# A change to a kernel

A Trainium2 kernel in Tile. Each change is traced through the code before it is run; then its result is given, and at the end why.

## The inputs

From the reference program:

~~~python
D_MODEL = 1024
BATCH = 1
SEQ = 1024
DEPTH = 1
MEM_LEN = 256
MIX_WIDTH = D_MODEL // 2
N_BRANCH = 4
GDN_HEADS = 4
GDN_HEAD_DIM = MIX_WIDTH // GDN_HEADS
GDN_CHUNK = 64
GDN_CONV = 4
S5_GROUP = 16
S5_GROUPS = MIX_WIDTH // S5_GROUP
S5_STATE = 64
LRU_BLOCKS = 8
LRU_BLOCK = MIX_WIDTH // LRU_BLOCKS
LRU_CONV = 4
LRU_C = 8.0
SC_CONV = 3
XA_HEADS = 4
XA_HEAD_DIM = D_MODEL // XA_HEADS
D_FF = 128 * ((8 * D_MODEL // 3 + 127) // 128)
FFN_CONV = 3
EPS = 1e-6
IN_SIZES = (3 * MIX_WIDTH, MIX_WIDTH, 2 * GDN_HEADS, 2 * GDN_HEADS, MIX_WIDTH, MIX_WIDTH, MIX_WIDTH,
            MIX_WIDTH, MIX_WIDTH, MIX_WIDTH, N_BRANCH * D_MODEL)
IN_WIDTH = sum(IN_SIZES)
kernel_name = "hybrid_parallel_gated_bidir_encoder"
~~~

The reference program's inputs, by name, type and shape:

~~~text
x: float32 [1, 1024, 1024]
mem: float32 [1, 256, 1024]
mix_norm: float32 [1, 1024]
w_in: float32 [1, 1024, 9232]
gdn_conv: float32 [1, 4, 1536]
gdn_a_log: float32 [1, 2, 4]
gdn_dt_bias: float32 [1, 2, 4]
gdn_out_norm: float32 [1, 128]
s5_lambda_re: float32 [1, 2, 32, 64]
s5_lambda_im: float32 [1, 2, 32, 64]
s5_log_step: float32 [1, 2, 32]
s5_b_re: float32 [1, 2, 32, 64, 16]
s5_b_im: float32 [1, 2, 32, 64, 16]
s5_c_re: float32 [1, 2, 32, 16, 64]
s5_c_im: float32 [1, 2, 32, 16, 64]
s5_d: float32 [1, 512]
s5_glu_w: float32 [1, 512, 512]
s5_glu_b: float32 [1, 512]
lru_conv_w: float32 [1, 4, 512]
lru_conv_b: float32 [1, 512]
lru_gate_a_w: float32 [1, 2, 8, 64, 64]
lru_gate_a_b: float32 [1, 2, 512]
lru_gate_x_w: float32 [1, 2, 8, 64, 64]
lru_gate_x_b: float32 [1, 2, 512]
lru_lambda: float32 [1, 2, 512]
sc_conv: float32 [1, 3, 512]
w_branch: float32 [1, 4, 512, 1024]
w_mix_out: float32 [1, 1024, 1024]
xa_norm: float32 [1, 1024]
xa_mem_norm: float32 [1, 1024]
xa_w_q: float32 [1, 1024, 1024]
xa_w_kv: float32 [1, 1024, 2048]
xa_w_o: float32 [1, 1024, 1024]
ffn_norm: float32 [1, 1024]
ffn_w_up: float32 [1, 1024, 5632]
ffn_conv_w: float32 [1, 3, 5632]
ffn_conv_b: float32 [1, 5632]
ffn_w_down: float32 [1, 2816, 1024]
final_norm: float32 [1024]
~~~

## The kernel

This version passes the check below. Parts that the changes do not touch are left out, as marked.

~~~python
import math
from contextlib import ExitStack
from functools import partial
import numpy as np
import concourse.bass as bass
import concourse.tile as tile
from concourse import mybir
from concourse._compat import with_exitstack
F32 = mybir.dt.float32
F32R = mybir.dt.float32r
AF = mybir.ActivationFunctionType
ALU = mybir.AluOpType
# ... lines 13 to 15 left out
P = 128
S = 1024
D = 1024
KD = 8
NFF = 22
EPS = 1e-6
ADD, SUB, MUL, MAX, MIN = ALU.add, ALU.subtract, ALU.mult, ALU.max, ALU.min
# ... lines 23 to 35 left out
def _consts():
    r = np.arange(P)
    m, c = r[:, None], r[None, :]
    o = {"ident": m == c, "trif": m <= c, "trib": m >= c}
    o = {k: v.astype(np.float32) for k, v in o.items()}
    o["ntrif"], o["ntrib"] = -o["trif"], -o["trib"]
    o["negf"] = np.where(m <= c, 0.0, -1e30)
    o["negb"] = np.where(m >= c, 0.0, -1e30)
    off = []
    for d in range(2):
        a, b = (m, c) if d == 0 else (c, m)
        off.append((a // 64 == b // 64) & (a // 32 % 2 == 1) & (b // 32 % 2 == 0))
    o["off"] = np.concatenate(off, 1)
    c32 = np.arange(32)[None, :]
    o["ma"] = np.concatenate([m % 32 < c32, m % 32 > c32], 1)
    o["i32"] = m % 32 == c32
    o["half"] = np.concatenate([m // 32 % 2 == 0, m // 32 % 2 == 1], 1)
    return np.concatenate([np.asarray(o[n], np.float32).reshape(P, w) for n, w in _CST], 1)
# ... lines 54 to 56 left out
def _layout(i):
    f = lambda n: np.asarray(i[n])
    cols = lambda v: v.reshape(-1, P).T
    taps = lambda w: w.reshape(w.shape[0], -1, P).transpose(2, 1, 0).reshape(P, -1)
    rep = lambda v: np.broadcast_to(v.reshape(1, -1), (P, v.size))
    dp = lambda v: v.transpose(0, 2, 1).reshape(P, -1)
    v = {
# ... lines 64 to 66 left out
        "sconv": taps(f("sc_conv")[0]), "fconv": taps(f("ffn_conv_w")[0]), "fconvb": cols(f("ffn_conv_b")[0]),
        "glub": cols(f("s5_glu_b")[0]), "lab": cols(f("lru_gate_a_b")[0]), "lxb": cols(f("lru_gate_x_b")[0]),
        "llam": cols(f("lru_lambda")[0]), "alog": rep(f("gdn_a_log")[0]), "dtb": rep(f("gdn_dt_bias")[0]),
        "s5d": np.tile(f("s5_d")[0].reshape(32, 16).T, (8, 1)), "lre": dp(f("s5_lambda_re")[0]),
        "lim": dp(f("s5_lambda_im")[0]), "lst": np.repeat(f("s5_log_step")[0], 64, axis=0),
    }
    lst = f("s5_log_step")[0]
    v["lst"] = np.broadcast_to(lst[:, None, :], (2, 64, 32)).reshape(P, 32)
    w = f("w_in")[0]
    wm = np.concatenate([w[:, :2048], w[:, 2064:]], 1)
    lw = np.zeros((P, 4, 2, 2, P), np.float32)
# ... lines 78 to 82 left out
    sb = lambda n: f(n)[0].transpose(0, 2, 1, 3).reshape(P, 512)
    sc = lambda n: f(n)[0].transpose(0, 3, 1, 2).reshape(P, 512)
    rows = lambda x: x.reshape(-1, 8, P).transpose(2, 1, 0)
    a = {
        "x": rows(f("x")[0]), "mem": rows(f("mem")[0]), "vec": np.concatenate([v[n] for n, _ in _VEC], 1),
        "cst": _consts(), "wi": _blocks(wm), "wba": w[:, 2048:2064].reshape(8, P, 16).transpose(1, 0, 2),
        "s5p": np.stack([sb("s5_b_re"), sb("s5_b_im"), sc("s5_c_re"), sc("s5_c_im")], 1),
        "wglu": _blocks(f("s5_glu_w")[0]), "lw": lw.transpose(1, 0, 2, 3, 4),
        "wbr": np.stack([_blocks(f("w_branch")[0, m]) for m in range(4)]),
# ... lines 92 to 94 left out
    return {k: np.ascontiguousarray(x, dtype=np.float32) for k, x in a.items()}
QKV, Z, S5U, LX, LG, SB, SC, SX, GT = 0, 12, 16, 20, 24, 28, 32, 36, 40
class _K:
    def __init__(self, ctx, tc, a):
        self.tc, self.nc, self.a = tc, tc.nc, a
        nc = self.nc
        pool = lambda **k: ctx.enter_context(tc.tile_pool(**k))
        self.const = pool(name="const", bufs=1)
        self.wp = pool(name="wp", bufs=3)
        self.dram = pool(name="dram", bufs=1, space=DRAM)
        self.pp = pool(name="pp", bufs=2, space=PSUM)
        self.sm = pool(name="sm", bufs=4, space=PSUM)
# ... lines 107 to 115 left out
        self.th = self.dram.tile([32, P, S], F32, name="thd")
        self.yd = self.dram.tile([4, 4, P, S], F32, name="yd")
        self.lo = "pool"
    def v(self, name, i=0, n=1):
        o = _OFF[name] + i
        return self.vec[:, o:o + n]
    def split(self, hi, lo, src, eng=None):
        self.nc.scalar.activation(hi, src, AF.Copy)
        e = self.nc.gpsimd if (eng or self.lo) == "pool" else self.nc.vector
        e.tensor_tensor(lo, src, hi.bitcast(F32), SUB)
    def weights(self, src, kt=8, pool=None, step=4):
        pool = pool or self.wp
        def part(k, n):
            raw = pool.tile([P, step, P], F32, name="wr")[:, :n]
            wh = pool.tile([P, step, P], F32R, name="wh")[:, :n]
            wl = pool.tile([P, step, P], F32R, name="wl")[:, :n]
            self.nc.sync.dma_start(raw, src[:, k:k + n])
            self.split(wh, wl, raw)
            return wh, wl
        return [(lambda k=k: part(k, min(step, kt - k))) for k in range(0, kt, step)]
    def mm3(self, ps, parts, rh, rl, n=S):
        step = min(n, 512)
        nb = len(parts)
        k = -1
        for b, part in enumerate(parts):
            wh, wl = part()
            m = wh.shape[1]
            for i in range(m):
                k += 1
                for j, (w, r) in enumerate(((wh, rh), (wh, rl), (wl, rh))):
# ... lines 146 to 148 left out
                    if not last:
                        yield True
    def proj(self, src, rh, rl, kt=8, n=S, **kw):
        ps = self.pp.tile([P, S], F32, name="pp")[:, :n]
        yield from self.mm3(ps, self.weights(src, kt, **kw), rh, rl, n=n)
        return ps
    def run(self, gen):
        while True:
            try:
                next(gen)
            except StopIteration as e:
                return e.value
    def stt(self, out, in0, s, in1, op0, op1):
        self.nc.vector.scalar_tensor_tensor(out, in0, s, in1, op0, op1)
    def tt(self, out, a, b, op, eng=None):
        (eng or self.nc.vector).tensor_tensor(out, a, b, op)
    def ts(self, out, a, s1, s2, op0, op1=None, eng=None):
        e = eng or self.nc.vector
        if op1 is None:
            e.tensor_scalar(out, a, s1, None, op0)
        else:
            e.tensor_scalar(out, a, s1, s2, op0, op1)
    def conv(self, out, src, taps, left, bias=0.0):
        n = out.shape[-1]
        self.nc.scalar.activation(out, src, AF.Identity, bias=bias, scale=taps[:, left:left + 1])
        for j in range(taps.shape[-1]):
            s = j - left
            if s < 0:
                self.stt(out[:, -s:], src[:, :n + s], taps[:, j:j + 1], out[:, -s:], MUL, ADD)
            elif s > 0:
                self.stt(out[:, :n - s], src[:, s:], taps[:, j:j + 1], out[:, :n - s], MUL, ADD)
    def rows(self, pool, col, nt, gp=False):
        dg = pool.tile([P, 8, P], F32, name="dg", bufs=1)[:, :nt]
        self.tt(dg, self.ident.unsqueeze(1).to_broadcast([P, nt, P]), col.unsqueeze(2).to_broadcast([P, nt, P]), MUL,
# ... lines 183 to 185 left out
        for o in range(0, nt * P, 512):
# ... lines 187 to 189 left out
            out.append(ps)
# ... lines 191 to 196 left out
    def rstd(self, pool, ss, scale, eps):
        n = ss.shape[-1]
        r = pool.tile([P, 8], F32, name="rstd")[:, :n]
        self.ts(r, ss, scale, eps, MUL, ADD)
        self.nc.gpsimd.tensor_tensor(r, r, self.mhalf[:, :n], ALU.pow)
        return r
    def sumsq(self, pool, x, n, accs):
        if not accs:
            acc = pool.tile([P, S], F32, name="sqa", bufs=1)[:, :n]
            self.nc.scalar.activation(acc, x, AF.Square)
            accs.append(acc)
# ... lines 208 to 211 left out
    def normed(self, pool, xs, acc, gain, hh, hl):
        r = self.rstd(pool, self.colsum(acc, 8), 1.0 / D, EPS)
        yield
        ps = self.rows(pool, r, 8)
        for k in range(KD):
            t = pool.tile([P, S], F32, name="hn")
            for i, p in enumerate(ps):
                c = slice(512 * i, 512 * i + 512)
                self.stt(t[:, c], xs(k)[:, c], self.v(gain, k), p, MUL, MUL)
            self.split(hh[:, k], hl[:, k], t, "dve")
        yield
# ... lines 223 to 225 left out
    def gained(self, pool, x, j, gain, hh, hl, accs):
        self.nc.scalar.activation(hh[:, j], x, AF.Copy, scale=self.v(gain, j))
        self.stt(hl[:, j], x, self.v(gain, j), hh[:, j].bitcast(F32), MUL, SUB)
        self.sumsq(pool, x, x.shape[-1], accs)
    def rrow(self, pool, keep, acc, n=S):
        r = self.rstd(pool, self.colsum(acc, n // P), 1.0 / D, EPS)
        yield
# ... lines 233 to 235 left out
        yield out
class Fill:
    def __init__(self):
        self.queue, self.mid = [], False
    def add(self, *gens):
        self.queue += gens
    def step(self):
        while self.queue:
            try:
                self.mid = next(self.queue[0])
                return True
            except StopIteration:
                self.queue.pop(0)
# ... lines 249 to 254 left out
    def flush(self):
        while self.mid:
            self.step()
    def drain(self):
        while self.step():
            pass
class SPhase:
    def __init__(self, K, ctx, hh, hl, fill):
        self.K, self.nc, self.tc, self.fill = K, K.nc, K.tc, fill
        self.hh, self.hl = hh, hl
        self.pool = ctx.enter_context(K.tc.tile_pool(name="sp", bufs=1))
        self.ring = ctx.enter_context(K.tc.tile_pool(name="spr", bufs=1))
    def parts(self, *boxes):
        at = []
        def part(w):
            if not at or at[-1] + w > S:
                at.append(0)
                self.box = self.big(boxes[len(at) - 1])
            at[-1] += w
            return self.box[:, at[-1] - w:at[-1]]
        return part
    def big(self, n):
        return self.ring.tile([P, S], F32, name=n)
    def project(self, blk):
        return self.K.proj(self.K.a["wi"][blk], self.hh, self.hl)
# ... lines 280 to 299 stand in the diff
        self.sp = softplus(K, self.parts("hf"), K.v("llam", 0, 8), -1.0)
        self.c4, self.c2n, self.hba, self.hbx = t("c4"), t("c2n"), t("hba"), t("hbx")
        K.ts(self.c4, self.sp, 2.0, None, MUL)
        K.ts(self.c2n, self.sp, -4.0, None, MUL)
        K.ts(self.hba, K.v("lab", 0, 8), 0.5, None, MUL)
        K.ts(self.hbx, K.v("lxb", 0, 8), 0.5, None, MUL)
    def lru(self, j):
        K, nc = self.K, self.nc
        lw = self.ring.tile([P, 2, 2, P], F32, name="lw")
        nc.sync.dma_start(lw, K.a["lw"][j])
        xc = self.big("xc")
        K.conv(xc, (yield from self.project(LX + j)), K.v("lconv", 4 * j, 4), 2, K.v("lconvb", j))
        yield False
        pg = yield from self.project(LG + j)
        gl = self.big("gl")
        nc.scalar.activation(gl, pg, AF.Gelu_apprx_tanh)
        yield False
        hs = []
        for d in range(2):
            i = 4 * d + j
            tg = []
            for k, b in ((0, self.hba), (1, self.hbx)):
                ps = K.pp.tile([P, S], F32, name="pp")
                for o in (0, 512):
# ... lines 324 to 335 stand in the diff
            K.ts(a, a, -1.0, 1.0, MUL, ADD)
            nc.scalar.activation(t2, t2, AF.Sqrt)
# ... lines 338 to 344 stand in the diff
        K.tt(hs[0], hs[0], hs[1], ADD)
        K.stt(hs[0], hs[0], 0.5, gl, MUL, MUL)
        nc.sync.dma_start(K.yd[2, j], hs[0])
# ... lines 348 to 357 stand in the diff
        self.apb = [self.pool.tile([P, G, 8], F32, name=f"apb{i}") for i in range(2)]
        self.apc = [self.pool.tile([P, G, 8], F32, name=f"apc{i}") for i in range(2)]
        self.a8r, self.a8i = [self.pool.tile([P, 64], F32, name=f"a8{i}") for i in range(2)]
# ... lines 361 to 445 stand in the diff
                              u[16 * g:16 * g + 16].rearrange("p (t c) -> p t c", c=P))
    def cmul(self, ap, x, y, o, tmps):
        K = self.K
        v = lambda q: q[:, 64 * o:64 * o + 64].rearrange("p (g j) -> p g j", j=16).unsqueeze(2).to_broadcast([P, 4, 8, 16])
        a = [z[:, 4 * o:4 * o + 4].unsqueeze(3).to_broadcast([P, 4, 8, 16]) for z in ap]
        x, y = v(x), v(y)
        for i, (t, p, q) in enumerate(zip(tmps, (a[0], a[1], a[0], a[1]), (x, y, y, x))):
            K.tt(t, p, q, MUL, self.nc.gpsimd if i % 2 else None)
    def tmps(self):
        return [self.ring.tile([P, 4, 8, 16], F32, name=f"cm{i}") for i in range(4)]
    def load_u(self, o):
        u = self.ring.tile([P, 4, P], F32, name="u", bufs=2)
        self.nc.sync.dma_start(u, self.ub[4 * o:4 * o + 4].rearrange("g t j c -> (t j) g c"))
        return u
    def s5_in(self):
        K, nc, fill = self.K, self.nc, self.fill
        s5 = self.s5
        late = []
        for o in range(8):
            t = self.tmps()
            self.cmul(self.apb, s5[:, 0], s5[:, 1], o, t)
            wb = [self.ring.tile([P, 4, 8, 16], F32, name=f"wb{d}") for d in range(2)]
            lo, hi = slice(0, 64), slice(64, P)
            for i, op in ((0, SUB), (1, ADD)):
                K.tt(t[2 * i], t[2 * i], t[2 * i + 1], op)
                r = (lo, hi)[i]
                nc.scalar.activation(wb[0][r], t[2 * i][lo], AF.Copy)
                nc.vector.tensor_copy(wb[1][r], t[2 * i][hi])
            u = self.load_u(o)
            wt = []
            for i in range(2):
                ps = K.sm.tile([P, 4, P], F32, name="sm")
                for g in range(4):
                    nc.tensor.transpose(ps[:, g], t[2 * i][:, g], K.ident)
                wt.append(self.ring.tile([P, 4, P], F32, name=f"wt{i}"))
                nc.scalar.activation(wt[i], ps, AF.Copy)
            L = self.ring.tile([P, 4, 256], F32, name="L")[0:16, :, 0:240]
            for q in range(2):
                pl = K.sm.tile([P, 512], F32, name="sm")[0:16, 0:480].rearrange("p (g n) -> p g n", g=2)
                for g2 in range(2):
                    g = 2 * q + g2
                    c0 = 64 * o + 16 * g
                    cf, cb = [x[:, c0:c0 + 16] for x in self.cd]
                    nc.tensor.matmul(pl[:, g2, 0:P], cf, wb[0][:, g], start=True, stop=False)
                    nc.tensor.matmul(pl[:, g2, P - 16:P], cb, wb[1][:, g, 0], start=False, stop=True)
                    nc.tensor.matmul(pl[:, g2, P:240], cb, wb[1][:, g, 1:8], start=True, stop=True)
                nc.scalar.activation(L[:, 2 * q:2 * q + 2], pl, AF.Copy)
            tT = self.ring.tile([P, 4, P], F32, name="tT", bufs=2)
            for k in range(8):
                nc.sync.dma_start(tT[16 * k:16 * k + 16], L[:, :, (7 - k) * 16:(7 - k) * 16 + P])
            for i in range(2):
                pv = K.sm.tile([P, 4, P], F32, name="sm")
                for g in range(4):
                    nc.tensor.matmul(pv[:, g], wt[i][:, g], u[:, g], start=True, stop=True)
# ... lines 500 to 505 left out
            late.append((o, tT))
            if o:
                self.s5_turn(*late.pop(0))
            fill(4)
        fill(8)
        self.s5_turn(*late.pop(0))
    def s5_turn(self, o, tT):
        K, nc = self.K, self.nc
# ... lines 514 to 516 left out
        tt = self.ring.tile([P, 4, P], F32, name="tt")
        nc.scalar.activation(tt, ps, AF.Copy)
        nc.sync.dma_start(self.tb[o], tt)
    def s5_c(self):
        K, nc = self.K, self.nc
        self.cd = [self.pool.tile([P, 512], F32, name=f"cd{d}") for d in range(2)]
        for d, c in enumerate(self.cd):
            r = slice(64 * d, 64 * d + 64)
            nc.scalar.activation(c[0:64], self.s5[r, 2], AF.Copy)
            K.ts(c[64:P], self.s5[r, 3], -1.0, None, MUL)
    def s5_scan(self):
# ... lines 528 to 530 left out
        for c in range(1, P):
            h = H[:, c - 1]
            sw = h.rearrange("p (r g) -> p r g", r=2)[:, ::-1]
            eng.tensor_tensor(t1[0], self.a8r, h, MUL)
            eng.tensor_tensor(t1[1].rearrange("p (r g) -> p r g", r=2),
                              self.a8i.rearrange("p (r g) -> p r g", r=2), sw, MUL)
            eng.tensor_tensor(t1[0], t1[0], t1[1], ADD)
            eng.tensor_tensor(H[:, c], H[:, c], t1[0], ADD)
    def s5_out(self, o):
        K, nc, H, s5 = self.K, self.nc, self.H, self.s5
        t = self.tmps()
        self.cmul(self.apc, s5[:, 2], s5[:, 3], o, t)
        ct = [self.ring.tile([P, 4, P], F32, name=f"wt{i}") for i in range(2)]
        f = lambda x: x.rearrange("p g t j -> p g (t j)")
        K.tt(ct[0], f(t[0]), f(t[1]), SUB)
        K.stt(ct[1], f(t[2]), -1.0, f(t[3]), MUL, SUB)
        u = self.load_u(o)
        tt = self.ring.tile([P, 4, P], F32, name="tT", bufs=2)
        nc.sync.dma_start(tt, self.tb[o])
        E = self.ring.tile([P, 2, 4, P], F32, name="L")
        nc.gpsimd.memset(E[0:64, :, :, 0:1], 0.0)
        nc.gpsimd.memset(E[64:P, :, :, P - 1:P], 0.0)
        for i in range(2):
            h = H[:, :, 32 * i + 4 * o:32 * i + 4 * o + 4].rearrange("p c g -> p g c")
            nc.scalar.activation(E[0:64, i, :, 1:P], h[0:64, :, 0:P - 1], AF.Copy)
            nc.vector.tensor_copy(E[64:P, i, :, 0:P - 1], h[64:P, :, P - 2::-1])
        ps = K.sm.tile([P, 4, P], F32, name="sm")
        for g in range(4):
            nc.tensor.matmul(ps[:, g], tt[:, g], u[:, g], start=True, stop=False)
            nc.tensor.matmul(ps[:, g], ct[0][:, g], E[:, 0, g], start=False, stop=False)
            nc.tensor.matmul(ps[:, g], ct[1][:, g], E[:, 1, g], start=False, stop=True)
        y = self.ring.tile([P, 4, P], F32, name="tt")
        for g in range(4):
            K.stt(y[:, g], u[:, g], K.v("s5d", 4 * o + g), ps[:, g], MUL, ADD)
        nc.scalar.activation(y, y, AF.Gelu_apprx_tanh)
        for t in range(8):
            nc.sync.dma_start(self.zb[4 * o:4 * o + 4, :, t].rearrange("g j c -> j g c"), y[16 * t:16 * t + 16])
    def s5_glu(self):
        K, nc = self.K, self.nc
# ... lines 570 to 583 stand in the diff
            K.stt(y.rearrange("p (c t) -> p t c", t=8), v(th), 1.0, v(r), ADD, MUL)
            nc.sync.dma_start(K.yd[1, k], y)
LN2H = 0.693145751953125
LN2L = math.log(2.0) - LN2H
def exact_exp(K, part, out, x):
    k, r, q = [part(x.shape[-1]) for _ in range(3)]
    K.ts(k, x, 1.0 / math.log(2.0), 12582912.0, MUL, ADD)
    K.ts(k, k, -12582912.0, None, ADD)
    K.stt(r, k, -LN2H, x, MUL, ADD)
    K.stt(r, k, -LN2L, r, MUL, ADD)
    K.ts(q, r, 1.0 / 5040, 1.0 / 720, MUL, ADD)
    for c in (120, 24, 6, 2, 1, 1):
        K.tt(q, q, r, MUL)
        K.ts(q, q, 1.0 / c, None, ADD)
    K.nc.vector.memset(r, 2.0)
    K.nc.gpsimd.tensor_tensor(k, r, k, ALU.pow)
    K.tt(out, q, k, MUL)
def softplus(K, part, x, sign):
    nc = K.nc
    z, w, w2, r, o = [part(x.shape[-1]) for _ in range(5)]
    K.stt(z, x, -1.0, x, MUL, MAX)
    K.ts(z, z, -1.0, None, MUL)
    exact_exp(K, part, z, z)
    K.ts(w, z, 2.0, None, ADD)
    nc.vector.reciprocal(w, w)
    K.tt(w, w, z, MUL)
    K.tt(w2, w, w, MUL)
    K.ts(r, w2, 1.0 / 17, 1.0 / 15, MUL, ADD)
    for k in (13, 11, 9, 7, 5, 3, 1):
        K.tt(r, r, w2, MUL)
        K.ts(r, r, 1.0 / k, None, ADD)
    K.tt(r, r, w, MUL)
    K.ts(o, x, sign, 0.0, MUL, MAX)
    K.stt(o, r, 2.0, o, MUL, ADD)
    return o
class Scalars:
    def __init__(self, K, ctx):
        self.K = K
        self.c = ctx.enter_context(K.tc.tile_pool(name="gs", bufs=1))
        self.t = lambda n, dt=F32: self.c.tile([P, 2, 4, 8], dt, name=f"g_{n}")
    def run(self, hh, hl, part):
        K, nc, t = self.K, self.K.nc, self.t
        tri = part(2 * P)
        nc.sync.dma_start(tri, K.a["cst"][:, P:3 * P])
        w = part(P).rearrange("p (a b) -> p a b", a=8)
        nc.sync.dma_start(w, K.a["wba"])
        wh = self.c.tile([P, 8, 16], F32R, name="wbah")
# ... lines 631 to 633 left out
        yield from K.mm3(ps, [lambda: (wh, wl)], hh, hl)
        row = part(S)[0:16]
        nc.scalar.activation(row, ps, AF.Copy)
        yield False
# ... lines 638 to 640 left out
        yield False
        pv = pt.rearrange("p t (b u) -> p b u t", b=2)
        f = lambda x: x.rearrange("p d h t -> p (d h) t")
        s4 = lambda: part(64).rearrange("p (d h t) -> p d h t", d=2, h=4)
        beta, g, x, gam = t("beta"), s4(), s4(), s4()
        nc.scalar.activation(f(beta), pv[:, 0], AF.Tanh, scale=0.5)
        K.ts(beta, beta, 0.5, 0.5, MUL, ADD)
        K.tt(f(x), pv[:, 1], K.v("dtb", 0, 8).unsqueeze(2).to_broadcast([P, 8, 8]), ADD)
        s = softplus(K, part, x.rearrange("p d h t -> p (d h t)"), 1.0)
        ea = part(8)
        exact_exp(K, part, ea, K.v("alog", 0, 8))
        K.ts(ea, ea, -1.0, None, MUL)
        K.tt(f(g), s.rearrange("p (u t) -> p u t", t=8), ea.unsqueeze(2).to_broadcast([P, 8, 8]), MUL)
        yield False
# ... lines 655 to 660 left out
        egn, kd, gl, eg, ngam = [t(n) for n in ("egn", "kd", "glast", "eg", "ngam")]
        nc.vector.tensor_copy(dn(gam), pg[:, 0])
        K.ts(ngam, gam, -1.0, None, MUL)
        gh, gl_ = t("gh", F32R), t("gl", F32R)
        nc.vector.tensor_copy(gh, gam)
        K.tt(gl_, gam, gh.bitcast(F32), SUB)
        K.tt(dn(kd), pg[:, 1], dn(gam), SUB)
        nc.scalar.activation(kd, kd, AF.Exp)
        K.tt(kd, kd, beta, MUL)
        nc.scalar.activation(dn(gl), pg[:, 1], AF.Exp)
        nc.scalar.activation(eg, gam, AF.Exp)
        K.ts(egn, eg, -1.0, None, MUL)
        self.beta, self.gh, self.gl_, self.egn, self.kd, self.glast, self.eg = beta, gh, gl_, egn, kd, gl, eg
        self.ngam = ngam
        yield False
class GPhase:
    def __init__(self, K, ctx, hh, hl, fill, sc):
        self.K, self.nc, self.tc, self.fill = K, K.nc, K.tc, fill
# ... lines 679 to 682 left out
        pool = lambda n, b: ctx.enter_context(K.tc.tile_pool(name=n, bufs=b))
# ... lines 684 to 708 left out
    def silu2(self, blk, ps, out=None):
        K, nc = self.K, self.nc
        c, th = self.w(0), self.w(1)
        K.conv(c, ps, K.v("gconv", 4 * blk, 4), 2)
        nc.scalar.activation(th, c, AF.Tanh, scale=0.5)
        o = c if out is None else out.rearrange("p a b -> p (a b)")
        K.stt(o, th, 1.0, c, ADD, MUL)
# ... lines 716 to 720 left out
    def power(self, name, ss, scale, eps):
        K = self.K
        r = self.r.tile([P, 8], F32, name=name)
        if isinstance(eps, float):
            K.ts(r, ss, scale, eps, MUL, ADD)
        else:
            K.stt(r, ss, scale, eps, MUL, ADD)
# ... lines 728 to 730 left out
        K, nc = self.K, self.nc
# ... lines 732 to 738 left out
    def keys(self, x, out):
        K, nc = self.K, self.nc
# ... lines 741 to 743 left out
        for q in range(2):
            ps = K.sm.tile([P, 4, P], F32, name="sm")
            pss.append(ps)
            for i in range(4):
                nc.tensor.transpose(ps[:, i], x[:, 4 * q + i], K.ident)
            sq = self.t3("w1")[:, 0:4]
# ... lines 750 to 752 left out
        for q in range(2):
            c = slice(4 * q, 4 * q + 4)
            K.tt(out[:, c], pss[q], r[:, c].unsqueeze(2).to_broadcast([P, 4, P]), MUL)
    def gram(self, a, b, name):
        K, nc = self.K, self.nc
# ... lines 758 to 764 left out
    def heads(self):
        K, nc, fill = self.K, self.nc, self.fill
        half = lambda gen, n: [next(gen) for _ in range(n)]
# ... lines 768 to 770 left out
        for h in range(4):
# ... lines 772 to 774 left out
            pq = K.run(self.proj(QKV + h))
# ... lines 776 to 778 left out
            q = self.silu2(h, pq, qT)
# ... lines 780 to 784 left out
            G = self.gram(kT, kT, "G")
            QK = self.gram(kT, qT, "QK")
            E, PT = self.E, self.t3("PT", u=16)
            self.PT = PT
            for d in range(2):
                c = slice(8 * d, 8 * d + 8)
                K.tt(PT[:, c], E[:, c], QK, MUL)
                for i in range(8):
                    u = 8 * d + i
                    K.stt(E[:, u], E[:, u], self.beta[:, d, h, i:i + 1], G[:, i], MUL, MUL)
# ... lines 795 to 799 left out
            K.ts(qs, ssq, 512 * EPS, 2048 * EPS * EPS, MUL, ADD)
# ... lines 801 to 803 left out
            fill(6)
# ... lines 805 to 808 left out
            K.stt(zs, zs, 1.0, pz, ADD, MUL)
            if h < 3:
                fill(58)
                raw = self.t3("kraw").rearrange("p a b -> p (a b)")
                nc.scalar.activation(raw, K.run(self.proj(QKV + 5 + h)), AF.Copy)
            else:
                fill(82)
# ... lines 816 to 822 left out
            fill.flush()
        fill(12)
# ... lines 825 to 832 left out
    def decays(self, h):
        K, nc = self.K, self.nc
        E = self.E = self.t3("E", u=16)
# ... lines 836 to 846 left out
    def natural(self):
        K, nc, E = self.K, self.nc, self.E
# ... lines 849 to 854 left out
    def base(self):
        K, nc, E = self.K, self.nc, self.E
# ... lines 857 to 875 left out
    def merge(self):
        K, nc, fill = self.K, self.nc, self.fill
        E, Bn, hf, Y, sm = self.E, self.Bn, self.half, self.Y, self.sm16
# ... lines 879 to 917 left out
        u0, u1, c0, c1 = slice(0, 8), slice(8, 16), slice(0, 32), slice(32, 64)
# ... lines 919 to 933 left out
    def chain(self, h):
        K, nc, fill = self.K, self.nc, self.fill
# ... lines 936 to 939 left out
        add = lambda: None
        mm = lambda out, a, b: nc.tensor.matmul(out, a, b, start=True, stop=True)
        for step in range(8):
            cs = (step, 7 - step)
# ... lines 944 to 947 left out
            if step:
                for d, c in enumerate(cs):
                    mm(pa[:, d], self.kT[:, c], St[d])
                pb = bank()
                for d, c in enumerate(cs):
                    mm(pb[:, d], self.qT[:, c], St[d])
            elif step < 7:
                pb = bank()
# ... lines 956 to 984 left out
            add = partial(self.outcome, h, step, cs, pb, pc, seen)
# ... lines 986 to 989 left out
        K, nc, o = self.K, self.nc, self.o
# ... lines 991 to 1003 left out
        K, nc, o = self.K, self.nc, self.o
# ... lines 1005 to 1012 left out
        K, nc, o, zs = self.K, self.nc, self.o, self.zs
# ... lines 1014 to 1023 left out
    K.nc.scalar.activation(t, ps, AF.Tanh, scale=0.5)
    K.nc.sync.dma_start(K.th[i], t)
    yield False
def branches(K, big):
    nc, tc = K.nc, K.tc
    mg = big.tile([P, 2, KD, S], F32R, name="big")
    with tc.tile_pool(name="br", bufs=1) as p, tc.tile_pool(name="brr", bufs=2) as r:
        acc = p.tile([P, KD, S], F32, name="acc")
        for n, m in enumerate((1, 2, 3, 0)):
            y = r.tile([P, 2, 4, S], F32R, name="yhl")
            sc = 0.25 if m < 2 else 0.5
            for k in range(4):
                raw = r.tile([P, S], F32, name="yraw")
                nc.sync.dma_start(raw, K.yd[m, k])
                nc.scalar.activation(y[:, 0, k], raw, AF.Copy, scale=sc)
                K.stt(y[:, 1, k], raw, sc, y[:, 0, k].bitcast(F32), MUL, SUB)
            for j in range(KD):
                th = r.tile([P, S], F32, name="thi")
                nc.sync.dma_start(th, K.th[8 * m + j])
                ps = K.run(K.proj(K.a["wbr"][m, j], y[:, 0], y[:, 1], 4))
                a = acc[:, j]
                if n == 0:
                    K.stt(a, th, 1.0, ps, ADD, MUL)
                else:
                    K.stt(th, th, 1.0, ps, ADD, MUL)
                    K.tt(a, a, th, ADD)
# ... lines 1050 to 1052 left out
def mem_kv(K, norm):
    nc, tc, a = K.nc, K.tc, K.a
    M = 256
    K.kvd = K.dram.tile([16, P, M], F32, name="kvd")
    with tc.tile_pool(name="kv", bufs=1) as p, tc.tile_pool(name="kvr", bufs=2) as r, \
            tc.tile_pool(name="kvw", bufs=5) as w:
# ... lines 1059 to 1065 left out
        for i in range(16):
            g = K.proj(a["wkv"][i], hm[:, 0], hm[:, 1], n=M, pool=w)
            if i < 2:
                for _ in range(18):
                    next(g)
                row = next(rr)
            if i in (1, 5, 8):
                next(norm)
            late.append((i, K.run(g)))
            while late and row is not None:
                j, ps = late.pop(0)
# ... lines 1077 to 1079 left out
def memory(K, p):
    nc = K.nc
    M = 256
    kT = p.tile([P, 2, KD, M], F32R, name="kT")
    vt = p.tile([P, 2, 2, D], F32R, name="vt")
    for i in range(KD):
        t = p.tile([P, M], F32, name="kvl", bufs=2)
        nc.sync.dma_start(t, K.kvd[i])
        K.split(kT[:, 0, i], kT[:, 1, i], t, "dve")
    for i in range(KD):
        t = p.tile([P, M], F32, name="kvl", bufs=2)
# ... lines 1091 to 1096 left out
        K.tt(vt[:, 1, :, c], ps, vt[:, 0, :, c].bitcast(F32), SUB)
    return kT, vt
def queries(K, xr, hx, qt, acc, ahead):
    rr = K.rrow(xr, xr, acc)
    row = None
    for i in range(KD):
# ... lines 1103 to 1105 left out
        if i == 0:
            for _ in range(14):
                next(g)
            next(rr)
        ps = K.run(g)
        if i == 0:
            row = next(rr)
        t = xr.tile([P, S], F32, name="hn")
# ... lines 1114 to 1116 left out
def scores(K, p, qt, kT, n):
    nc = K.nc
    M = 256
# ... lines 1120 to 1126 left out
    st = p.tile([P, 4], F32, name="st", bufs=4)
    nc.vector.reduce_max(st[:, 0:1], ps, axis=AX.X)
    K.ts(st[:, 1:2], st[:, 0:1], -0.0625, None, MUL)
    e = p.tile([P, M], F32, name="pe", bufs=4)
    nc.scalar.activation(e, ps, AF.Exp, bias=st[:, 1:2], scale=0.0625, accum_out=st[:, 2:3])
    nc.vector.reciprocal(st[:, 3:4], st[:, 2:3])
    K.ts(e, e, st[:, 3:4], None, MUL)
    return e
AHEAD = 3
def attend(K, p, pe, qt, ot, kT, vt, es):
    nc = K.nc
    M = 256
    def weigh(e, pt, t):
        pq = K.sm.tile([P, 512], F32, name="sm")[:, :M].rearrange("p (b c) -> p b c", b=2)
        for b in range(2):
            nc.tensor.transpose(pq[:, b], e[:, b * P:b * P + P], K.ident)
        c = slice(t % 4 * P, t % 4 * P + P)
        nc.scalar.activation(pt[:, 0, :, c], pq, AF.Copy)
        K.tt(pt[:, 1, :, c], pq, pt[:, 0, :, c].bitcast(F32), SUB)
    def values(h, q, pt):
        for k in range(2):
# ... lines 1148 to 1153 left out
            K.tt(ot[:, 1, d, c], ps, ot[:, 0, d, c].bitcast(F32), SUB)
            yield
    pv = []
    for n in range(AHEAD, len(UNITS) + AHEAD):
        if n < len(UNITS):
            es[n] = scores(K, pe, qt, kT, n)
        for v in list(pv):
            if next(v, 0) == 0:
                pv.remove(v)
        m = n - AHEAD
        h, t = UNITS[m]
        if t % 4 == 0:
            pt = p.tile([P, 2, 2, 512], F32R, name="pt", bufs=2)
        weigh(es.pop(m), pt, t)
        if t % 4 == 3:
            pv.append(values(h, t // 4, pt))
# ... lines 1170 to 1172 left out
def ffn(K, X, hf, acc, xr, out):
    nc, tc, a = K.nc, K.tc, K.a
    groups = [(4 * i, min(4, NFF - 4 * i)) for i in range((NFF + 3) // 4)]
    with tc.tile_pool(name="ff", bufs=2) as r:
        rr = K.rrow(xr, xr, acc)
        row = []
        def up(f0, n):
            gs = []
            for i in range(n):
                f = f0 + i
                c = [r.tile([P, S], F32, name=f"c{b}", bufs=1) for b in range(2)]
                for b in range(2):
                    fb = f + NFF * b
                    g = K.proj(a["wup"][fb], hf[:, 0], hf[:, 1])
                    if not row:
                        for _ in range(14):
                            next(g)
                        next(rr)
                    ps = K.run(g)
                    if not row:
                        row.append(next(rr))
                    t = r.tile([P, S], F32, name="ut")
                    K.tt(t, ps, row[0], MUL)
                    K.conv(c[b], t, K.v("fconv", 3 * fb, 3), 1, K.v("fconvb", fb))
                nc.scalar.activation(c[0], c[0], AF.Silu)
                K.tt(c[0], c[0], c[1], MUL)
                g = r.tile([P, 2, S], F32R, name="g", bufs=7)
                K.split(g[:, 0], g[:, 1], c[0], "dve")
                gs.append(g)
# ... lines 1202 to 1212 left out
        def part(f0, n, gs, step, c, early):
            acc = sq = None
            for j in range(KD):
                wh, wl = K.weights(a["wdn"][j][:, f0:f0 + n], n)[0]()
                ps = K.pp.tile([P, S], F32, name="pp")[:, :512]
                for i, g in enumerate(gs):
                    for k, (w, x) in enumerate(((wh, 0), (wh, 1), (wl, 0))):
                        nc.tensor.matmul(ps, w[:, i], g[:, x, c], start=i == 0 and k == 0, stop=i == n - 1 and k == 2)
                K.tt(X[:, j, c], X[:, j, c], ps, ADD)
                if j > 1:
                    K.tt(acc, acc, sq, ADD)
                sq = xr.tile([P, S], F32, name="hn")[:, :512] if j else xr.tile([P, S], F32, name="sqa")[:, :512]
                nc.scalar.activation(sq, X[:, j, c], AF.Square)
                acc = acc if j else sq
                if j in step:
                    yield
            K.tt(acc, acc, sq, ADD)
            yield
            r = K.rstd(xr, K.colsum(acc, 4), 1.0 / D, EPS)
            yield
            row = K.rows(xr, r, 4, early)[0]
            if early:
                rs = xr.tile([P, S], F32, name="rrow")[:, :512]
                nc.scalar.activation(rs, row, AF.Copy)
                row = rs
            for j in range(KD):
                if early:
                    nc.scalar.activation(X[:, j, c], X[:, j, c], AF.Copy, scale=K.v("finn", j))
                    nc.gpsimd.tensor_tensor(X[:, j, c], X[:, j, c], row, MUL)
                else:
                    K.stt(X[:, j, c], X[:, j, c], K.v("finn", j), row, MUL, MUL)
                nc.sync.dma_start(out[:, j, c], X[:, j, c])
            yield
# ... lines 1246 to 1252 left out
        one, two = [part(f0, n, gs, (1, 5) if q else (), slice(512 * q, 512 * q + 512), not q) for q in range(2)]
        with tc.manual_schedule(engines={mybir.EngineType.DVE}):
            for g in (one, two, one, two, one, two, two, two):
                next(g)
@with_exitstack
def tile_trunk(ctx, tc, a, out):
    ctx.enter_context(tc.manual_schedule(engines={mybir.EngineType.PE}))
    K = _K(ctx, tc, a)
    nc = tc.nc
    big = ctx.enter_context(tc.tile_pool(name="big", bufs=1))
    h = big.tile([P, 2, KD, S], F32R, name="big")
    hh, hl = h[:, 0], h[:, 1]
    with tc.tile_pool(name="xin", bufs=2) as xp:
        X = xp.tile([P, KD, S], F32, name="X", bufs=1)
        def norm():
            acc = []
            for k in range(KD):
                nc.sync.dma_start(X[:, k], a["x"][:, k])
                K.sumsq(xp, X[:, k], S, acc)
            yield
            yield from K.normed(xp, lambda k: X[:, k], acc[0], "mixn", hh, hl)
        mem_kv(K, norm())
    K.lo = "dve"
    fill = Fill()
    with tc.tile_pool(name="tho", bufs=1) as tp, ExitStack() as gs:
        gates = [gate_tile(K, tp, i, hh, hl) for i in range(32)]
        sc = Scalars(K, gs)
        with ExitStack() as c:
# ... lines 1281 to 1287 stand in the diff
            s.lru_prep()
            for j in range(4):
                s.s5_u(j)
            s.s5_in()
            waits = [12, 12, 46, 0]
            for go in sc.run(hh, hl, s.parts("xc", "gl", "hf")):
                if not go:
                    fill(waits.pop(0))
            fill(310)
            for o in range(8):
                s.s5_out(o)
                fill(12)
            fill(48)
            s.s5_glu()
            fill.drain()
        K.lo = "pool"
        fill.add(*gates[6:])
        with ExitStack() as c:
            g = GPhase(K, c, hh, hl, fill, sc)
            g.heads()
            fill.drain()
    mg = branches(K, big)
    x1d = K.dram.tile([KD, P, S], F32, name="x1d")
    right = ExitStack()
    with tc.tile_pool(name="bq", bufs=1) as bq:
        with tc.tile_pool(name="at", bufs=1) as at:
            with tc.tile_pool(name="xr", bufs=1) as xr:
                hx = bq.tile([P, 2, KD, S], F32R, name="bigq")
                acc = []
                with tc.tile_pool(name="x1", bufs=1) as xp:
                    for j in range(KD):
# ... lines 1319 to 1321 left out
                        K.residual(xr, x, ps, j, "xan", hx[:, 0], hx[:, 1], acc)
                        nc.sync.dma_start(x1d[j], x)
                kT, vt = memory(K, at)
                qt = big.tile([P, 2, KD, S], F32R, name="big")
                es = {}
                queries(K, xr, hx, qt, acc[0], lambda: es.update({n: scores(K, at, qt, kT, n) for n in range(AHEAD)}))
            with tc.tile_pool(name="att", bufs=1) as p:
                ot = bq.tile([P, 2, KD, S], F32R, name="bigq")
                attend(K, p, at, qt, ot, kT, vt, es)
        xr = right.enter_context(tc.tile_pool(name="xr2", bufs=1, side="right"))
        X = xr.tile([P, KD, S], F32, name="X")
        hf = big.tile([P, 2, KD, S], F32R, name="big")
        acc = []
        for j in range(KD):
            nc.sync.dma_start(X[:, j], x1d[j])
            ps = K.run(K.proj(a["wo"][j], ot[:, 0], ot[:, 1]))
            K.residual(xr, X[:, j], ps, j, "ffnn", hf[:, 0], hf[:, 1], acc)
    ffn(K, X, hf, acc[0], xr, out)
    right.close()
def kernel(**inputs):
# ... lines 1342 to 1351 left out
    y = np.asarray(r.results[0]["out"])
    return np.ascontiguousarray(y.transpose(2, 1, 0).reshape(1, S, D))
~~~

## The check

Each version is built for the chip and then run in the instruction-level simulator with its race detector on. The run must end, and the outputs must be finite and agree with the reference within bounds. A version can fail by a data race, a semaphore race, a deadlock, NaN or inf, wrong values, a read of memory that it has not written, or a refusal by the build. The simulator fills memory that was never written with NaN and refuses most reads of bytes that still belong to an earlier tile. Tile gives a tile its slot at its first write; tiles of one tag take their slots in the order in which the code first writes them, while other ready work may be reordered; a deadlock over slots is found when the kernel is built.

## Change 1, to the kernel above

~~~diff
--- before.py
+++ after.py
@@ -280,20 +280,31 @@
     def short_conv(self, j):
         K, nc = self.K, self.nc
         pc = yield from self.project(SC + j)
-        c = self.big("w0")
+        c = self.big("sa")
         nc.scalar.activation(c, pc, AF.Copy)
         yield False
         px = yield from self.project(SX + j)
-        cx = self.big("w1")
-        K.tt(cx, px, c, MUL)
-        cv = self.big("w2")
-        K.conv(cv, cx, K.v("sconv", 3 * j, 3), 1)
+        K.tt(c, px, c, MUL)
+        cv = self.big("sb")
+        K.conv(cv, c, K.v("sconv", 3 * j, 3), 1)
         yield False
         pb = yield from self.project(SB + j)
-        y = self.big("w3")
-        K.tt(y, pb, cv, MUL)
-        nc.sync.dma_start(K.yd[3, j], y)
+        K.tt(cv, pb, cv, MUL)
+        nc.sync.dma_start(K.yd[3, j], cv)
         yield False
+    def pair(self, j):
+        gens = [self.lru(j), self.short_conv(j)]
+        n = 0
+        while gens:
+            g = gens[0 if n < 2 else n % len(gens)]
+            n += 1
+            try:
+                more = True
+                while more:
+                    more = next(g)
+                    yield more
+            except StopIteration:
+                gens.remove(g)
     def lru_prep(self):
         K, nc = self.K, self.nc
         t = lambda n, w=8: self.pool.tile([P, w], F32, name=n)
@@ -324,12 +335,12 @@
                     nc.tensor.matmul(ps[:, o:o + 512], lw[:, k, d], xc[:, o:o + 512], start=True, stop=True)
                     if o == 0:
                         yield True
-                t = self.big(f"w{k}")
+                t = self.big(("la", "li")[k])
                 nc.scalar.activation(t, ps, AF.Tanh, bias=b[:, i:i + 1], scale=0.5)
                 tg.append(t)
                 yield False
             thr, thi = tg
-            a, t2 = self.big("w2"), self.big("w3")
+            a, t2 = thr, self.big("lt")
             nc.scalar.activation(t2, thr, AF.Tanh, bias=self.c4[:, i:i + 1], scale=self.c4[:, i:i + 1])
             nc.scalar.activation(a, thr, AF.Exp, bias=self.c2n[:, i:i + 1], scale=self.c2n[:, i:i + 1])
             K.stt(a, a, 1.0, t2, ADD, MUL)
@@ -338,7 +349,7 @@
             K.stt(t2, a, 1.0, t2, ADD, MUL)
             K.stt(thi, thi, 1.0, xc, ADD, MUL)
             K.tt(thi, thi, t2, MUL)
-            h = self.big("hf") if d == 0 else self.big("w0")
+            h = self.big("hf") if d == 0 else t2
             r = (lambda x: x) if d == 0 else (lambda x: x[:, ::-1])
             nc.vector.tensor_tensor_scan(r(h), r(a), r(thi), 0.0, MUL, ADD)
             hs.append(h)
@@ -348,10 +359,8 @@
     def s5_prep(self):
         K, nc, tc = self.K, self.nc, self.tc
         G = 32
-        N = [0]
-        def t(w=G):
-            N[0] += 1
-            return tmp.tile([P, w], F32, name=f"s5t{N[0]}")
+        part = self.parts("xc", "gl")
+        t = lambda n=G: part(n)
         s5 = self.s5 = self.pool.tile([P, 4, 512], F32, name="s5p")
         nc.sync.dma_start(s5, K.a["s5p"])
         H = self.H = self.pool.tile([P, P, 64], F32, name="H")
@@ -361,85 +370,84 @@
         ub = self.ub = K.dram.tile([32, 8, 16, P], F32, name="ubuf")
         self.tb = K.dram.tile([8, P, 4, P], F32, name="tbuf")
         self.zb = K.dram.tile([32, 16, 8, P], F32, name="zbuf")
-        with tc.tile_pool(name="s5tmp", bufs=1) as tmp:
-            st, lr, th, mag = t(), t(), t(), t()
-            box = [t(), t(), t()]
-            def part(w):
-                box.append(box.pop(0))
-                return box[-1]
-            li = K.v("lim", 0, G)
-            exact_exp(K, part, st, K.v("lst", 0, G))
-            K.ts(lr, K.v("lre", 0, G), -1e-4, None, MIN)
-            K.tt(mag, lr, st, MUL)
-            exact_exp(K, part, mag, mag)
-            K.tt(th, li, st, MUL)
-            k = t()
-            K.ts(k, th, 1.0 / (2 * math.pi), 12582912.0, MUL, ADD)
-            K.ts(k, k, -12582912.0, None, ADD)
-            c1 = 6.28125
-            c2 = float(np.float32(int((2 * math.pi - c1) * 2 ** 20) / 2 ** 20))
-            c3 = 2 * math.pi - c1 - c2
-            for c in (c1, c2, c3):
-                K.stt(th, k, -c, th, MUL, ADD)
-            K.ts(th, th, 3.1415925, -3.1415925, MIN, MAX)
-            sn, cs = t(), t()
-            K.stt(cs, th, -1.0, th, MUL, MAX)
-            K.ts(cs, cs, -1.0, math.pi / 2, MUL, ADD)
-            nc.scalar.activation(sn, th, AF.Sin)
-            nc.scalar.activation(cs, cs, AF.Sin)
-            pw = [tmp.tile([P, 9, G], F32, name=f"pw{i}") for i in range(2)]
-            re, im = pw
-            nc.vector.memset(re[:, 0], 1.0)
-            nc.vector.memset(im[:, 0], 0.0)
-            K.tt(re[:, 1], mag, cs, MUL)
-            K.tt(im[:, 1], mag, sn, MUL)
-            q = [tmp.tile([P, 4, G], F32, name=f"pq{i}") for i in range(2)]
-            for n in (1, 2, 4):
-                br = re[:, n:n + 1].to_broadcast([P, n, G])
-                bi = im[:, n:n + 1].to_broadcast([P, n, G])
-                xr, xi = re[:, 1:n + 1], im[:, 1:n + 1]
-                q0, q1 = q[0][:, :n], q[1][:, :n]
-                K.tt(q0, xr, br, MUL)
-                K.tt(q1, xi, bi, MUL)
-                K.tt(re[:, n + 1:2 * n + 1], q0, q1, SUB)
-                K.tt(q0, xr, bi, MUL)
-                K.tt(q1, xi, br, MUL)
-                K.tt(im[:, n + 1:2 * n + 1], q0, q1, ADD)
-            for i in range(2):
-                r = pw[i].rearrange("p n g -> p g n")
-                nc.vector.tensor_copy(self.apb[i][0:64], r[0:64, :, 7::-1])
-                nc.vector.tensor_copy(self.apb[i][64:P], r[64:P, :, 0:8])
-                nc.vector.tensor_copy(self.apc[i][0:64], r[0:64, :, 1:9])
-                nc.vector.tensor_copy(self.apc[i][64:P], r[64:P, :, 8:0:-1])
-            for o in (0, G):
-                nc.vector.tensor_copy(self.a8r[:, o:o + G], re[:, 8])
-                K.ts(self.a8i[:, o:o + G], im[:, 8], -1.0 if o == 0 else 1.0, None, MUL)
-            den, q0, q1, am, fr, fi = t(), t(), t(), t(), t(), t()
-            K.tt(den, lr, lr, MUL)
-            K.tt(q0, li, li, MUL)
-            K.tt(den, den, q0, ADD)
-            nc.vector.reciprocal(den, den)
-            K.ts(am, re[:, 1], -1.0, None, ADD)
-            K.tt(q0, am, lr, MUL)
-            K.tt(q1, im[:, 1], li, MUL)
-            K.tt(q0, q0, q1, ADD)
-            K.tt(fr, q0, den, MUL)
-            K.tt(q0, im[:, 1], lr, MUL)
-            K.tt(q1, am, li, MUL)
-            K.tt(q0, q0, q1, SUB)
-            K.tt(fi, q0, den, MUL)
-            b3 = lambda x: x.unsqueeze(2).to_broadcast([P, G, 16])
-            v3 = lambda x: x.rearrange("p (g j) -> p g j", j=16)
-            w = [x.rearrange("p g t j -> p (g t) j") for x in self.tmps()]
-            br, bi = v3(s5[:, 0]), v3(s5[:, 1])
-            for o, x, y in ((w[0], fr, br), (w[1], fi, bi), (w[2], fr, bi), (w[3], fi, br)):
-                K.tt(o, b3(x), y, MUL)
-            K.tt(br, w[0], w[1], SUB)
-            K.tt(bi, w[2], w[3], ADD)
+        st, lr, th, mag = t(), t(), t(), t()
+        box = [t(), t(), t()]
+        def turn(w):
+            box.append(box.pop(0))
+            return box[-1]
+        li = K.v("lim", 0, G)
+        exact_exp(K, turn, st, K.v("lst", 0, G))
+        K.ts(lr, K.v("lre", 0, G), -1e-4, None, MIN)
+        K.tt(mag, lr, st, MUL)
+        exact_exp(K, turn, mag, mag)
+        K.tt(th, li, st, MUL)
+        k = t()
+        K.ts(k, th, 1.0 / (2 * math.pi), 12582912.0, MUL, ADD)
+        K.ts(k, k, -12582912.0, None, ADD)
+        c1 = 6.28125
+        c2 = float(np.float32(int((2 * math.pi - c1) * 2 ** 20) / 2 ** 20))
+        c3 = 2 * math.pi - c1 - c2
+        for c in (c1, c2, c3):
+            K.stt(th, k, -c, th, MUL, ADD)
+        K.ts(th, th, 3.1415925, -3.1415925, MIN, MAX)
+        sn, cs = t(), t()
+        K.stt(cs, th, -1.0, th, MUL, MAX)
+        K.ts(cs, cs, -1.0, math.pi / 2, MUL, ADD)
+        nc.scalar.activation(sn, th, AF.Sin)
+        nc.scalar.activation(cs, cs, AF.Sin)
+        pw = [t(n=9 * G).rearrange("p (n g) -> p n g", n=9) for i in range(2)]
+        re, im = pw
+        nc.vector.memset(re[:, 0], 1.0)
+        nc.vector.memset(im[:, 0], 0.0)
+        K.tt(re[:, 1], mag, cs, MUL)
+        K.tt(im[:, 1], mag, sn, MUL)
+        q = [t(n=4 * G).rearrange("p (n g) -> p n g", n=4) for i in range(2)]
+        for n in (1, 2, 4):
+            br = re[:, n:n + 1].to_broadcast([P, n, G])
+            bi = im[:, n:n + 1].to_broadcast([P, n, G])
+            xr, xi = re[:, 1:n + 1], im[:, 1:n + 1]
+            q0, q1 = q[0][:, :n], q[1][:, :n]
+            K.tt(q0, xr, br, MUL)
+            K.tt(q1, xi, bi, MUL)
+            K.tt(re[:, n + 1:2 * n + 1], q0, q1, SUB)
+            K.tt(q0, xr, bi, MUL)
+            K.tt(q1, xi, br, MUL)
+            K.tt(im[:, n + 1:2 * n + 1], q0, q1, ADD)
+        for i in range(2):
+            r = pw[i].rearrange("p n g -> p g n")
+            nc.vector.tensor_copy(self.apb[i][0:64], r[0:64, :, 7::-1])
+            nc.vector.tensor_copy(self.apb[i][64:P], r[64:P, :, 0:8])
+            nc.vector.tensor_copy(self.apc[i][0:64], r[0:64, :, 1:9])
+            nc.vector.tensor_copy(self.apc[i][64:P], r[64:P, :, 8:0:-1])
+        for o in (0, G):
+            nc.vector.tensor_copy(self.a8r[:, o:o + G], re[:, 8])
+            K.ts(self.a8i[:, o:o + G], im[:, 8], -1.0 if o == 0 else 1.0, None, MUL)
+        den, q0, q1, am, fr, fi = t(), t(), t(), t(), t(), t()
+        K.tt(den, lr, lr, MUL)
+        K.tt(q0, li, li, MUL)
+        K.tt(den, den, q0, ADD)
+        nc.vector.reciprocal(den, den)
+        K.ts(am, re[:, 1], -1.0, None, ADD)
+        K.tt(q0, am, lr, MUL)
+        K.tt(q1, im[:, 1], li, MUL)
+        K.tt(q0, q0, q1, ADD)
+        K.tt(fr, q0, den, MUL)
+        K.tt(q0, im[:, 1], lr, MUL)
+        K.tt(q1, am, li, MUL)
+        K.tt(q0, q0, q1, SUB)
+        K.tt(fi, q0, den, MUL)
+        b3 = lambda x: x.unsqueeze(2).to_broadcast([P, G, 16])
+        v3 = lambda x: x.rearrange("p (g j) -> p g j", j=16)
+        w = [x.rearrange("p g t j -> p (g t) j") for x in self.tmps()]
+        br, bi = v3(s5[:, 0]), v3(s5[:, 1])
+        for o, x, y in ((w[0], fr, br), (w[1], fi, bi), (w[2], fr, bi), (w[3], fi, br)):
+            K.tt(o, b3(x), y, MUL)
+        K.tt(br, w[0], w[1], SUB)
+        K.tt(bi, w[2], w[3], ADD)
     def s5_u(self, j):
         K, nc = self.K, self.nc
         ps = self.K.run(self.project(S5U + j))
-        u = self.big("w0" if j % 2 else "w1")
+        u = self.big("sa" if j % 2 else "sb")
         nc.scalar.activation(u.rearrange("p (t c) -> p t c", c=P), ps.rearrange("p (c t) -> p t c", t=8), AF.Copy)
         for g in range(8):
             nc.sync.dma_start(self.ub[8 * j + g].rearrange("t j c -> j t c"),
@@ -570,14 +578,14 @@
         zc = lambda k: self.zb[8 * k:8 * k + 8].rearrange("g j t c -> (g j) (t c)")
         z = self.pool.tile([P, 2, 4, S], F32R, name="H")
         for k in range(4):
-            r = self.big("w0" if k % 2 else "w1")
+            r = self.big("sa" if k % 2 else "sb")
             nc.sync.dma_start(r, zc(k))
             K.split(z[:, 0, k], z[:, 1, k], r)
         hb = self.pool.tile([P, 4], F32, name="hglb")
         K.ts(hb, K.v("glub", 0, 4), 0.5, None, MUL)
         for k in range(4):
             ps = K.run(K.proj(K.a["wglu"][k], z[:, 0], z[:, 1], 4))
-            th, r, y = self.big("w0"), self.big("w1"), self.big("w2")
+            th, r, y = self.big("la"), self.big("li"), self.big("lt")
             nc.sync.dma_start(r, zc(k))
             nc.scalar.activation(th, ps, AF.Tanh, bias=hb[:, k:k + 1], scale=0.5)
             v = lambda q: q.rearrange("p (t c) -> p t c", c=P)
@@ -1281,7 +1289,7 @@
             s = SPhase(K, c, hh, hl, fill)
             fill.add(*gates[:3])
             for j in range(4):
-                fill.add(s.short_conv(j), s.lru(j))
+                fill.add(s.pair(j))
             fill.add(*gates[3:6])
             s.s5_prep()
             s.s5_c()
~~~

### Trace

1. Hunks in order.
   - `short_conv`: tags `w0`..`w3` become `sa` and `sb`, with two products done in place.
   - `pair(j)`: new, alternates segments of `lru(j)` and `short_conv(j)`.
   - `lru`: gate tiles move to `la`/`li`, `a` becomes `thr` in place, `t2` is `lt`, and the second scan output is `t2`.
   - `s5_prep`: the `s5tmp` pool is replaced by `self.parts("xc", "gl")`, and the rotating helper becomes `turn`.
   - `s5_u`: staging in `sa`/`sb`.
   - `s5_glu`: staging in `sa`/`sb`, then `la`/`li`/`lt`.
   - Trunk: `fill.add(s.short_conv(j), s.lru(j))` becomes `fill.add(s.pair(j))`.

2. `short_conv` values. `K.tt(c, px, c, MUL)` is elementwise with one PSUM input and one SBUF input, at the same addresses. The Trainium skill allows VectorE one PSUM tensor input. `K.conv(cv, c, ...)` has distinct source and destination. `K.tt(cv, pb, cv, MUL)` is the same form as the first product. The values are unchanged.

3. `lru` values. Does `a = thr` destroy a value still wanted? `t2` is made from `thr` first, then `nc.scalar.activation(a, thr, AF.Exp, ...)` is the last read of `thr`. The later lines use `a`, `t2`, `thi` and `xc`. The scan into `t2` reads `a` and `thi`; `K.tt(thi, thi, t2, MUL)` was the last read of the old `t2`. For d=1, `hf` still holds `hs[0]` and `lt` holds `hs[1]`. This closes.

4. `s5_prep` packing. Seven 32-wide tiles, `k`, `sn` and `cs` make 320. The two `pw` add 576, giving 896. The first `q` brings 1024, and `at[-1] + w > S` is false there. The second `q` opens `gl` at 128, and the six last tiles reach 320. Two boxes suffice. `turn` hands `exact_exp` three different tiles. No fill runs inside `s5_prep`, so its boxes are finished before `lru` can start.

5. Space. The ring loses four 4 KiB tags and gains five, a net of 4096 bytes. The removed `s5tmp` held 16·128 + 2·1152 + 2·512 = 5376 bytes while the ring was open. The peak does not grow from these.

6. Order of the queued generators. All ring tags have one slot. `ctx.enter_context(tc.manual_schedule(engines={mybir.EngineType.PE}))` fixes TensorE order to code order. A suspended generator that holds a ring tile, while other code takes the same tag, is therefore the risk. The steps must be counted.

7. Step length. In `mm3`, `if not last` stands in the body of the `j` loop, so there is one yield per (k-tile, j). That gives 24 products and 23 yields, with the closing `yield False` making 24 steps per projection. A gate is 24 steps. `lru` is 24 + 24 + 4·2 = 56 (its last line is the store, with no yield). `short_conv` is 72. A pair is 128. The queue runs 72 steps of gates, then 512 of pairs, ending at step 584, then three more gates.

8. `pair` order. n=0 is LX (24), n=1 LG (48), n=2 the first gate of d=0 (50), n=3 SC (74), n=4 second gate (76), n=5 SX (100), n=6 finishes d=0 and does the first gate of d=1 (102), n=7 SB (126), n=8 second gate of d=1 (128). Next comes the end of `short_conv`, then the elementwise rest of `lru`.

9. Printed fills before `s5_glu`: 8·4 + 8 = 40 in `s5_in`; 12 + 12 + 46 + 0 = 70 around `sc.run`; 310; 8·12 = 96; 48. The total is 564. Lines 500 to 505, 528 to 530 and the body of the fill call are left out. Write x for any extra steps there.

10. At x = 0, `s5_glu` starts at step 564, which is pair 3 at 564 − 72 − 384 = 108, six steps into SB. What is held? `short_conv(3)` holds `cv` in `sb`, whose last accesses are `K.tt(cv, pb, cv, MUL)` and its store. `lru(3)` holds `thr` of d=1 in `la`, together with `lw`, `xc`, `gl` and `hf`.

11. `s5_glu` with k=0 then does `r = self.big("sb")` and `nc.sync.dma_start(r, zc(k))`. That first write needs the old `sb` released, which needs the `pb` product, which needs the remaining 18 (k-tile, j) products of SB on TensorE. Those are only issued in `fill.drain()`, after `s5_glu`. Ahead of them in TensorE order stand the `wglu` projections, which read `z`, which `K.split(z[:, 0, k], z[:, 1, k], r)` fills from `r`. TensorE waits for `z`, `z` for `sb`, and `sb` for later TensorE work. This is a cycle.

12. Does an `la` cycle stand beside it? `th` of the first `wglu` projection needs `la`, held by `lru(3)` until its elementwise tail. That tail needs the d=1 second gate on TensorE, also issued after `s5_glu`. With `pp` at two slots, the third projection cannot start until the first is evacuated into `th`. This is a second cycle.

13. Was the earlier order safe at the same count? At 564 steps `lru(3)` would be 20 steps from its end, at 36 of 56, inside the LG projection. It would hold only `lw` and `xc`, and `s5_glu` took `w0`, `w1` and `w2`, none of them held by anything suspended. So the count agrees with the passing version, and the new order is what breaks it.

14. Could hidden fills save it? At x ≥ 20 all pairs could be finished before `s5_glu`. The other meeting point is `sc.run(hh, hl, s.parts("xc", "gl", "hf"))`. There `tri` (256) and `w` (128) lie in `xc`, `row` fills `gl`, and `g` lies in `hf`. Before the third wait, `g` is only just computed, and the sums over it are in left-out lines 655 to 660. `tri` has no printed read before that point, so its use is expected there on TensorE.

15. After the third wait the queue stands at 110 + x, which is 38 + x steps into pair 0. At x = 0, `lru(0)` has issued its `xc` conv but only part of LG on TensorE, so the scalar sums can still run ahead of that conv. From x = 11 on, TensorE has already been given `nc.tensor.matmul(ps[:, o:o + 512], lw[:, k, d], xc[:, o:o + 512], ...)`. That needs the new `xc`, which needs the old box released, which needs the sums that come later on TensorE. In the earlier order `short_conv(0)` covered the first 72 steps, so `xc` was not touched there until x reached about 58.

16. If those extra steps fall before the sums, x below 20 closes the cycle of step 11 and x of 11 or more closes that of step 15. The step 15 branch rests on unseen lines; step 11 rests on printed ones plus the plain reading of the fill call.

17. Weighing. Values, packing and operand rules close. The first fault by the printed counts is the `sb` and `la` reuse in `s5_glu` while pair 3 is suspended, a wait cycle through TensorE's fixed order. It does not depend on timing, so the build should find it. The forecast is a deadlock over ring slots.

Verdict before the run: it deadlocks (chance of passing: 10 in 100).

### Result

The version deadlocked.

~~~text
DeadlockException: Deadlock detected!
Tile li_4762 (needed by I-4764, InstDMACopy from kernel.py::589) is waiting for a slot of tag 'li' (without tag= or offset=, a tile's tag is its name) of pool 'spr' (bufs=1); all of that tag's slots are held by li_4724.
Tile wh_4770 (needed by I-4773, InstActivation from kernel.py::123) is waiting for a slot of tag 'wh' (without tag= or offset=, a tile's tag is its name) of pool 'wp' (bufs=3); all of that tag's slots are held by wh_4656, wh_4694, wh_4732.
Tile sb_4674 (needed by I-4675, InstDMACopy from kernel.py::582) is waiting for a slot of tag 'sb' (without tag= or offset=, a tile's tag is its name) of pool 'spr' (bufs=1); all of that tag's slots are held by sb_4634.
Tile wr_4907 (needed by I-4910, InstDMACopy from kernel.py::132) is waiting for a slot of tag 'wr' (without tag= or offset=, a tile's tag is its name) of pool 'wp' (bufs=3); all of that tag's slots are held by wr_4769, wr_4807, wr_4856.
If the tiles on a line above must be live at the same time, raise bufs= for their tag or give some of them another tag.
  line 1357, in kernel: with tile.TileContext(nc, schedule_with_timeline_sim=True) as tc:
~~~

## Trying a fix

Step 11 found it: sb_4674 at line 582 is the first s5_glu staging tile, and sb_4634 is cv of the suspended short_conv(3). The li, wh and wr lines queue up behind it. Pair 3 must end before s5_glu, which also clears step 12's la cycle.

~~~diff
--- before.py
+++ after.py
@@ -1307,4 +1307,6 @@
                 fill(12)
             fill(48)
+            while len(fill.queue) > 3:
+                fill.step()
             s.s5_glu()
             fill.drain()
~~~

Only gates[3:6] stay queued, so the SB products and the elementwise tail of pair 3 precede s5_glu in code. Its sb, la, li and lt tiles are then released without later TensorE work. One gate may stay suspended, holding one pp slot and one set of weight tiles, as a projection did in the passing version. No space is added. The message lists no wait from the scalar phase, so step 15 looks harmless; wrong values remain a small risk. Chance of passing: 88 in 100.

The patched version passed the check.

The run confirms that ending pair 3 first removes the deadlock; the patched version was not run on a chip. The patch cures the fault and keeps every line of the change. It gives up the freedom to leave 20 steps and the tail of pair 3 until `fill.drain()`. "Pair 3 must end before s5_glu" is too strong: staging under tags that no suspended generator holds would also break the cycle.

## Why change 1 failed

The rule, from the code and the message: work that an in-order engine must finish first must not depend on a slot whose holder can be released only by later work of that engine. Here `manual_schedule` makes TensorE that engine: the `wglu` projections need `z`, and so the `sb` slot, and the rest of the SB projection stands behind them. Before change 1, `lru(3)` stood suspended at this point with only `lw` and `xc` of the ring, while `s5_glu` used `w0` to `w2`.

On a chip. The build stops while the instructions are being ordered, so no program exists and nothing reaches a chip.

The trace in hindsight. Step 11 decided it, on the counts of steps 7 to 10, and names the `sb` cycle of the message.

Step 6, "All ring tags have one slot": `u` and `tT` have `bufs=2`. Step 12, "the third projection cannot start": the suspended SB projection already holds one of two `pp` slots, so it is the second `wglu` projection that waits. Step 14, "At x ≥ 20 all pairs could be finished": the elementwise tail of `lru(3)` runs on step 585, so x must be at least 21. Step 16, "x below 20 closes the cycle of step 11": the SB projection, its product and its store are all issued by step 126 of the pair, so the `sb` cycle closes only for x below 18.

Steps 9, 14, 15 and 16 left x open over unseen lines; the ids fit x = 0, and the patched version passed with the scalar phase untouched, so the `xc` doubt of step 15 was not met. The `la` cycle of step 12 is not reported; the patched version removes it too, because its loop also runs the tail of `lru(3)` before `s5_glu`.

To carry over. When queued generators are interleaved under a fixed TensorE order, count the steps to each point where other code takes a one-slot tag, and list what the suspended generator holds there and which later matmul releases it.
